# A change to a kernel

A Trainium2 kernel in raw Bass. Each change is traced through the code before it is run; then its result is given, and at the end why.

## The inputs

From the reference program:

~~~python
D_MODEL = 1024
BATCH = 1
SEQ = 512
DEPTH = 2
GRID_W = 64
CTX_LEN = 256
MIX_WIDTH = D_MODEL
NA_HEADS = 6
NA_HEAD_DIM = 64
NA_WIDTH = NA_HEADS * NA_HEAD_DIM
NA_WIN_H = 8
NA_WIN_W = 16
NA_QBLOCK = 16
NA_STRIP = NA_QBLOCK + NA_WIN_W
DIFF_HEADS = 4
DIFF_QK_DIM = 48
DIFF_V_DIM = 2 * DIFF_QK_DIM
DIFF_WIDTH = DIFF_HEADS * DIFF_V_DIM
DIFF_QBLOCK = 128
ROPE_BASE = 10000.0
CONV_WIDTH = MIX_WIDTH - NA_WIDTH - DIFF_WIDTH
CONV_TAPS = 31
COL_SPLITS = (NA_WIDTH, NA_WIDTH, DIFF_WIDTH, DIFF_WIDTH,
              NA_WIDTH, NA_WIDTH, DIFF_WIDTH, DIFF_WIDTH,
              CONV_WIDTH, CONV_WIDTH, CONV_WIDTH)
IN_COLS = 4 * NA_WIDTH + 4 * DIFF_WIDTH + 3 * CONV_WIDTH
EPS = 1e-6
NEG_INF = -1e30
CHUNK = 64
NORM_EPS = 1e-6
FFN_HALF = 0.5
D_FF = 2816
A_HEAD_DIM = 64
A_WIDTH = D_MODEL // 2
A_HEADS = A_WIDTH // A_HEAD_DIM
W_LORA = 64
A_LORA = 64
G_LORA = 128
GN_EPS = 64e-5
A_PROJ = 3 * A_WIDTH + W_LORA + A_LORA + G_LORA
B_WIDTH = D_MODEL // 2
B_BLOCKS = 8
def setup_inputs(seed=0):
    out = dict(first_inputs(seed))
    for name, value in second_inputs(seed + 1).items():
        if name != "x":
            out[name + "_2"] = value
    return out
def setup_inputs(seed=0):
    import zlib
    import numpy as np
    out = dict(_drawn_inputs(seed))
    spreads = {}
    factors = {'na_rpb': 8.0,
     'diff_lq1': 3.847,
     'diff_lk1': 3.18,
     'conv_b': 3.907,
     'conv_ln_b': 6.978,
     'l0_k_k_2': 34.151,
     'l0_k_a_2': 4.872,
     'l0_lnx_b_2': 5.23,
     'l0_gate_a_b_2': 8.0,
     'l0_gate_x_b_2': 8.0,
     'l0_ffn2_post_g_2': 3.397,
     'l1_ffn1_post_g_2': 3.596,
     'l1_ffn2_pre_g_2': 3.256,
     'l1_ffn2_post_g_2': 4.622,
     'l1_mix_post_g_2': 3.031}
    for name, (base, spread) in spreads.items():
        noise = np.random.default_rng([zlib.crc32(name.encode()), seed]).standard_normal(out[name].shape)
        drawn = base * np.exp(spread * noise) if base else spread * noise
        out[name] = __import__('jax').numpy.asarray(drawn.astype(out[name].dtype))
    for name, factor in factors.items():
        out[name] = (out[name] * factor).astype(out[name].dtype)
    return out
~~~

## The kernel

This version passes the check below. Parts that the changes do not touch are left out, as marked.

~~~python
import itertools
import math
from contextlib import ExitStack
import numpy as np
import concourse.bass as bass
from concourse import mybir
P = 128
D = 1024
DT = D // P
T = 512
TC = 256
TA = T + TC
# ... lines 13 to 23 left out
CONV_TOK = PAD + T + PAD + TC + PAD
CONV_OUT = T + PAD + TC
# ... lines 26 to 55 left out
    at, out = 0, {}
# ... lines 57 to 111 left out
    def sig(self, name, *event, by=1):
        if name not in self.sems:
            self.sems[name] = self.new("s_" + name)
        self.count[name] = self.count.get(name, 0) + by
        self.latest = (self.sems[name], self.count[name])
        if event:
            self.value[event] = self.latest
        return self.sems[name], by
    def also(self, *event):
        self.value[event] = self.latest
    def at(self, *event):
        return self.value[event] if self.final else (None, 0)
    def last(self):
        return self.latest
# ... lines 126 to 128 left out
    def wait_ge(self, sem, value):
        if self.final and self.reached.get(id(sem), 0) < value:
            self.reached[id(sem)] = value
            self.e.wait_ge(sem, value)
class Mute:
    def then_inc(self, sem, by):
        return self
# ... lines 136 to 140 left out
def build(nc, ins, out_dram):
# ... lines 142 to 145 left out
    ADD, SUB, MUL, MAX = ALU.add, ALU.subtract, ALU.mult, ALU.max
    ctx = ExitStack()
    with ctx:
# ... lines 149 to 151 left out
        sig, also, at, last = counts.sig, counts.also, counts.at, counts.last
        x_lat = sb("x_lat", [P, DT, T])
        x_ctx_at = nc.sbuf_base
        x_ctx = sb("x_ctx", [P, DT, TC])
# ... lines 156 to 161 left out
        sb("h_region", [P, 2 * DT * TA])
# ... lines 163 to 173 left out
        class Area:
            made = 0
            def __init__(self, start=None):
                self.at = work_at if start is None else start
                self.end = (h_at + 4 * 2 * DT * TA) if start is not None and start < work_at else work_at + 4 * WORK
# ... lines 179 to 188 left out
        h_hi, h_lo = area.take(DT, TA, dtype=f32r), area.take(DT, TA, dtype=f32r)
# ... lines 190 to 204 left out
        def spans(total):
            return [(0, T), (T, TA)] if total == TA else [(0, total)]
# ... lines 207 to 277 left out
        class Squares:
# ... lines 279 to 310 left out
            def added(self, q, e, s, j):
# ... lines 312 to 316 left out
                e.tensor_tensor(a, a, self.slot_of(s, j)[:, 0:c1 - c0], ADD).then_inc(
# ... lines 318 to 341 left out
        class Norm:
            def __init__(self, tag, total, gain, shift, x_event, place, on_pe):
                self.tag, self.total, self.gain, self.shift, self.x_event = tag, total, gain, shift, x_event
                sq = [place.take(T) for _ in range(2)]
                self.squares = Squares((tag, "x"), total, sq, place.take(TA), place.take(TA), 4, on_pe)
# ... lines 347 to 383 left out
            def lo(self, q, e, i):
# ... lines 385 to 387 left out
                e.scalar_tensor_tensor(h_lo[:, j, c0:c1], self.full[i % 3][:, 0:c1 - c0], self.shift(j, s),
                                       h_hi[:, j, c0:c1].bitcast(f32), ADD, SUB).then_inc(
# ... lines 390 to 435 left out
        class AddNormed:
# ... lines 437 to 444 left out
            def dve(self, q, e, s, j):
# ... lines 446 to 451 left out
                e.tensor_tensor(x, x, y, ADD).then_inc(*sig("x_new", self.tag, "x", s, j))
# ... lines 453 to 634 left out
        class ProjectOut:
# ... lines 636 to 678 left out
            def dve(self, q, e):
                for m in range(DT):
                    for n, _ in self.names[m]:
                        rest_of_weights(q, e, n, dve=True)
                    for s, (c0, c1) in enumerate(spans(self.total)):
# ... lines 684 to 688 left out
                        if self.add:
                            e.tensor_tensor(yy, yy, b, ADD).then_inc(*sig("evicted_dve", "evicted", u))
# ... lines 691 to 821 left out
        class Modulation:
# ... lines 823 to 858 left out
            def begin_dve(self, q, e):
# ... lines 860 to 863 left out
                for l in range(DEPTH):
# ... lines 865 to 868 left out
                    e.tensor_scalar(lam_col[:, 3:4], lam_col[:, 2:3], -1.0, -lam_init, MUL, ADD).then_inc(
# ... lines 870 to 875 left out
                for s in range(2):
                    e.tensor_tensor(mods[0][:, 0:16, s].rearrange("p (g c) -> p g c", g=4),
                                    banks[7].rearrange("p (c g m) -> p g c m", c=4, g=4)[:, :, :, s], b, ADD).then_inc(
# ... lines 879 to 883 left out
            def scale_dve(self, q, e, l):
                for s in range(2):
                    q.wait_ge(*last())
                    e.tensor_scalar(gs[l][:, :, s], mods[l][:, 8:16, s], 1.0, None, ADD).then_inc(*sig("mod_step"))
# ... lines 888 to 909 left out
            def third_dve(self, q, e, n):
# ... lines 911 to 915 left out
                for s in range(2):
                    out = mods[l][:, 8 * t:8 * t + 8, s].rearrange("p (g c) -> p g c", g=2)
                    e.tensor_tensor(out, v[:, 0:2, :, s], b, ADD).then_inc(*sig("mod_step"))
                    q.wait_ge(*last())
                    e.tensor_tensor(out, v[:, 2:4, :, s], out, ADD).then_inc(*sig("mod_step", "mod third", n))
# ... lines 921 to 932 left out
        class NaStage:
            KEYS = (0, GRID_W, 3 * GRID_W, 4 * GRID_W)
            TILES = ((0, 1), (4, 5), (5, 6), (2, 3))
            def __init__(self, l, total, place, mix, norm, mod):
                self.l, self.total, self.mix, self.tag, self.mod = l, total, mix, f"na{l}", mod
                self.norm = norm
                self.kT, self.qT, self.v = place.take(3, TA), place.take(3, TA), place.take(9, NA_W)
# ... lines 940 to 946 left out
                self.k_of = Project(names(0), P, norm, TA)
                self.v_of = ByColumns(Project(names(1), P, norm, TA), self.v, [self.s[n][:, 0, :] for n in range(2)])
                self.g_of = Project(names(5), P, norm, total)
                self.q_of = Project(names(4), P, norm, total)
                self.steps = [(p, b) for p in range(3) for b in range(5 if total == TA else 4)]
# ... lines 952 to 956 left out
            def st(self, k):
                return stat[:, 16 * (k % 4):16 * (k % 4) + 16]
# ... lines 959 to 980 left out
            def scores_pe(self, q, e, k):
# ... lines 982 to 984 left out
                for part in range(2):
                    for i in range(2):
                        h = slice(64 * i, 64 * i + 64)
                        if b < 4:
                            keys = (T, TA) if part else (self.KEYS[b], self.KEYS[b] + 256)
                            queries = slice(b * P, (b + 1) * P)
                        else:
                            keys, queries = (T, TA), slice(T + part * P, T + (part + 1) * P)
                        t = mm(e, self.bank(k, i)[:, 256 * part:256 * part + 256], self.qT[h, p, queries],
                               self.kT[h, p, keys[0]:keys[1]], True, True)
# ... lines 995 to 1049 left out
            def exp_act(self, q, e, k):
                p, b = self.steps[k]
                st = self.st(k)
                for i in range(2):
# ... lines 1054 to 1057 left out
                    for u in range(2):
# ... lines 1059 to 1061 left out
                        e.activation(s[:, c], src[:, c], ACT.Exp, bias=st[:, n:n + 1],
                                     accum_out=st[:, 8 + 2 * i + u:9 + 2 * i + u]).then_inc(
# ... lines 1064 to 1082 left out
            def max_dve(self, q, e, k):
                p, b = self.steps[k]
                st = self.st(k)
# ... lines 1086 to 1088 left out
                for i in range(2):
                    bank = self.bank(k, i)
                    if b < 4:
                        if k >= 3:
                            q.wait_ge(*at(self.tag, "turned", k - 3, i))
                        e.tensor_tensor_reduce(self.s[k % 3][:, i, 0:256], bank[:, 0:256],
                                               self.bias[p % 2][:, i, (0, 1, 1, 2)[b], :], 1.0, NEG, ADD, MAX,
                                               st[:, 2 * i:2 * i + 1]).then_inc(*sig("softmax"))
                        e.reduce_max(st[:, 2 * i + 1:2 * i + 2], bank[:, 256:512], X_AXIS).then_inc(*sig("softmax"))
                        q.wait_ge(*last())
                        e.tensor_scalar(st[:, 4 + 2 * i:5 + 2 * i], st[:, 2 * i:2 * i + 1], st[:, 2 * i + 1:2 * i + 2], -1.0,
                                        MAX, MUL).then_inc(*sig("softmax", self.tag, "max", k, i))
                    else:
                        e.reduce_max(st[:, 2 * i:2 * i + 2], bank.rearrange("p (u n) -> p u n", u=2), X_AXIS).then_inc(
                            *sig("softmax"))
                        q.wait_ge(*last())
                        e.tensor_scalar(st[:, 4 + 2 * i:6 + 2 * i], st[:, 2 * i:2 * i + 2], -1.0, None, MUL).then_inc(
                            *sig("softmax", self.tag, "max", k, i))
            def sums_dve(self, q, e, k):
                p, b = self.steps[k]
                st = self.st(k)
                q.wait_ge(*at(self.tag, "exp", k, 0))
                q.wait_ge(*at(self.tag, "exp", k, 1))
                if b < 4:
                    both = st[:, 8:12].rearrange("p (i u) -> p i u", i=2)
                    e.tensor_tensor(st[:, 0:2], both[:, :, 0], both[:, :, 1], ADD).then_inc(*sig("softmax"))
                    q.wait_ge(*last())
                    e.reciprocal(st[:, 12:14], st[:, 0:2]).then_inc(*sig("softmax"))
                else:
                    e.reciprocal(st[:, 12:16], st[:, 8:12]).then_inc(*sig("softmax"))
# ... lines 1119 to 1121 left out
                for n in range(2 if b < 4 else 4):
                    at4 = 2 * n if b < 4 else n
                    e.tensor_scalar(self.diag[k % 2][:, at4, :], ident, st[:, 12 + n:13 + n], None, MUL).then_inc(
                        *sig("softmax", self.tag, "diag", k))
            def out_dve(self, q, e, k):
# ... lines 1127 to 1133 left out
                else:
                    m = self.mix[:, p, T:TA]
                    e.tensor_tensor(m, banks[6][:, 0:TC], m, MUL).then_inc(*sig("na_out", self.tag, "out", k))
# ... lines 1137 to 1141 left out
            def pool(self, q, e):
                for p in range(2):
                    q.wait_ge(*at(self.norm.tag, "lo", (len(spans(TA))) * DT - 1))
# ... lines 1145 to 1149 left out
        class LateStage:
            def __init__(self, l, total, place, mix, norm, mod):
                self.l, self.total, self.mix, self.tag, self.mod = l, total, mix, f"late{l}", mod
                self.kd, self.qd = place.take(4, TA), place.take(4, TA)
# ... lines 1154 to 1163 left out
                self.k_of = Project(names(2), P, norm, TA)
                self.v_of = ToTokens(Project(names(3), P, norm, TA), self.v, self.raw)
# ... lines 1166 to 1168 left out
                self.p1, self.p2 = [place.take(TA) for _ in range(2)], [place.take(TA) for _ in range(2)]
                self.pt = [place.take(TA) for _ in range(2)]
# ... lines 1171 to 1174 left out
                two = total == TA
# ... lines 1176 to 1273 left out
            def rope_pool(self, q, e, project, name, dst):
                for n in project.pieces:
                    rest_of_weights(q, e, n)
                    for i, m, s in self.rotated(project):
                        if project.pieces[m] != n:
                            continue
                        d = dst[:, m, 0:T]
                        q.wait_ge(*at("evicted", project.group(m, s)))
                        e.tensor_tensor(d, self.raw[i % 2], C("cos"), MUL).then_inc(
                            *sig("rope", self.tag, name, "cos", i))
                        q.wait_ge(*last())
                        q.wait_ge(*at(self.tag, name, "sin", i))
                        e.tensor_tensor(d, d, self.tmp[i % 2], ADD).then_inc(
                            *sig("rope", self.tag, name, "rope", i))
            def keys(self, k):
                return TC if self.steps[k][1] >= 4 else TA
            def scores(self, k):
                return psum[:, 1536 * (k % 2):1536 * (k % 2) + 1536].rearrange("p (w n) -> p w n", w=2)
            def st(self, k):
                return stat[:, 16 * (k % 4):16 * (k % 4) + 16]
            def pe(self, q, e, drain):
                for project in self.conv_of:
                    project.pe(q, e)
                self.mod_pe(q, e, 1)
                self.rope_pe(q, e, self.k_of, "k")
                self.v_of.pe(q, e)
                self.mod_pe(q, e, 2)
                self.rope_pe(q, e, self.q_of, "q")
                gates = [(m, s) for m, s, *_ in self.g_of.each()]
                self.g_of.pe(q, e, lambda q, e, m, s: self.ln_pe(q, e, gates.index((m, s))))
                self.mod_pe(q, e, 3)
                for project in (self.k_of, self.g_of, self.q_of):
                    for m, s, c0, c1, u, bank in project.each():
                        q.wait_ge(*at("evicted", u))
                for name in "kq":
                    q.wait_ge(*at(self.tag, name, "rope", 3))
                for s, *_ in self.ln_parts():
                    q.wait_ge(*at(self.tag, "ln root", s))
                q.wait_ge(*at(self.tag, "q", "sin", 3))
                if self.mod is not None:
                    q.wait_ge(*at("mod third", 3))
                self.scores_pe(q, e, 0)
                for k in range(self.n + 4):
                    if 3 <= k < self.n + 3:
                        self.values_pe(q, e, k - 3)
                    if k >= 4:
                        self.back_pe(q, e, k - 4)
                    if 2 <= k < self.n + 2:
                        self.turn_pe(q, e, k - 2)
                    if k + 1 < self.n:
                        self.scores_pe(q, e, k + 1)
                    drain(q, e, k - self.n)
            def mod_pe(self, q, e, n):
                if self.mod is not None:
                    self.mod.turn_pe(q, e, banks[7], n)
            def mod_dve(self, q, e, n):
                if self.mod is not None:
                    self.mod.third_dve(q, e, n)
            def scores_pe(self, q, e, k):
                h_, i = self.steps[k]
                c = slice(i * P, (i + 1) * P)
                s = self.scores(k)
                if k >= 2:
                    q.wait_ge(*at(self.tag, "exp", k - 2, 1))
                local = self.keys(k) == TA
                for parts in zip((512, 0, 256), (256, 512, 0)) if local else ((0, 0),):
                    for w, a in enumerate(parts):
                        if w and local and a == 0:
                            q.wait_ge(*at(self.tag, "s shared", k))
                        r, keys = slice(64 * w, 64 * w + 64), a - 256 if a else T
                        t = mm(e, s[:, w, a:a + 256], self.qd[r, h_, c], self.kd[r, h_, keys:keys + 256], True, True)
                        if w == 0 and a == 512:
                            t.then_inc(*sig("diff_shared", self.tag, "s shared", k))
                t.then_inc(*sig("diff_scores", self.tag, "s", k))
            def turn_pe(self, q, e, k):
                p = self.p1[k % 2]
                q.wait_ge(*at(self.tag, "p", k))
                if k >= 2:
                    q.wait_ge(*at(self.tag, "fin", k - 2))
                if k:
                    q.wait_ge(*at(self.tag, "copied", k - 1, 0))
                for j in range(2):
                    t = turned(e, banks[7][:, j * P:(j + 1) * P], p[:, j * P:(j + 1) * P])
                t.then_inc(*sig("diff_turned", self.tag, "turned", k, 0))
                if self.keys(k) == TA:
                    if k:
                        q.wait_ge(*at(self.tag, "o", k - 1))
                    for j in range(4):
                        t = turned(e, banks[6][:, j * P:(j + 1) * P], p[:, (2 + j) * P:(3 + j) * P])
                    t.then_inc(*sig("diff_turned", self.tag, "turned", k, 1))
            def values_pe(self, q, e, k):
                h_, i = self.steps[k]
                n = self.keys(k) // P
                for half in range(n // 4 + 1):
                    q.wait_ge(*at(self.tag, "copied", k, half))
                if k:
                    q.wait_ge(*at(self.tag, "o", k - 1))
                for j in range(n):
                    t = mm(e, banks[6][:, 0:DF_V], self.pt[k % 2][:, j * P:(j + 1) * P],
                           self.v[:, 4 + j if j < 2 else j - 2, h_ * DF_V:(h_ + 1) * DF_V], j == 0, j == n - 1)
                t.then_inc(*sig("diff_values", self.tag, "values", k))
            def back_pe(self, q, e, k):
                q.wait_ge(*at(self.tag, "normed", k))
                if k + 1 < self.n:
                    q.wait_ge(*at(self.tag, "copied", k + 1, 0))
                if k:
                    q.wait_ge(*at(self.tag, "fin", k - 1))
                turned(e, banks[7][0:DF_V, 0:P], self.o_sb[k % 2]).then_inc(*sig("diff_back", self.tag, "back", k))
            def act(self, q, e, out_piece, drain):
                self.conv_act(q, e)
                self.rope_act(q, e, self.k_of, "k", self.kd)
                for i in (2, 3):
                    q.wait_ge(*at(self.tag, "k", "rot", i))
                    q.wait_ge(*at(self.tag, "k", "cos", i))
                self.v_of.act(q, e)
                self.rope_act(q, e, self.q_of, "q", self.qd)
                for g, (m, s, c0, c1, u, bank) in enumerate(self.g_of.each()):
                    round_weights(q, e, self.g_of.pieces[m])
                    q.wait_ge(*at("projected", u))
                    e.activation(self.mix[0:96, 3 + m, c0:c1], bank, ACT.Silu).then_inc(
                        *sig("evicted_act", "evicted", u))
                    self.ln_act(q, e, g)
                round_weights(q, e, out_piece)
                e.preload_act_table_set("natural_log_exp_and_others")
                for k in range(self.n + 3):
                    if k >= 3:
                        self.root_act(q, e, k - 3)
                    if 2 <= k < self.n + 2:
                        self.copy_act(q, e, k - 2)
                    if k < self.n:
                        self.exp_act(q, e, k)
                    drain(q, e, k - self.n)
            def root_act(self, q, e, k):
                st = self.st(k)
                q.wait_ge(*at(self.tag, "o", k))
                e.activation(self.o_sq, self.o_sb[k % 2], ACT.Square, accum_out=st[:, 9:10]).then_inc(*sig("diff_root"))
                q.wait_ge(*last())
                e.activation(st[:, 10:11], st[:, 9:10], ACT.Ln, scale=1.0 / DF_V, bias=eps).then_inc(*sig("diff_root"))
                q.wait_ge(*last())
                e.activation(st[:, 11:12], st[:, 10:11], ACT.Exp, scale=-0.5).then_inc(
                    *sig("diff_root", self.tag, "o root", k))
            def copy_act(self, q, e, k):
                if k >= 2:
                    q.wait_ge(*at(self.tag, "values", k - 2))
                q.wait_ge(*at(self.tag, "turned", k, 0))
                e.activation(self.pt[k % 2][:, 0:TC], banks[7][:, 0:TC], ACT.Copy).then_inc(
                    *sig("diff_copied", self.tag, "copied", k, 0))
                if self.keys(k) == TA:
                    q.wait_ge(*at(self.tag, "turned", k, 1))
                    e.activation(self.pt[k % 2][:, TC:TA], banks[6], ACT.Copy).then_inc(
                        *sig("diff_copied", self.tag, "copied", k, 1))
            def exp_act(self, q, e, k):
                st, n = self.st(k), self.keys(k)
                q.wait_ge(*at(self.tag, "max", k))
                if k >= 2:
                    q.wait_ge(*at(self.tag, "turned", k - 2, self.keys(k - 2) // TA))
                for w, p in enumerate((self.p1[k % 2], self.p2[k % 2])):
                    e.activation(p[:, 0:n], self.scores(k)[:, w, 0:n], ACT.Exp, bias=st[:, 2 + w:3 + w],
                                 accum_out=st[:, 4 + w:5 + w]).then_inc(
                        *sig("diff_exp", self.tag, "exp", k, w))
            def taps(self, q, e):
                for k in range(TAPS):
                    for m in range(2):
                        yy, uu = self.y[:, m, 0:self.n_y], self.u[:, m, k:k + self.n_y]
                        w = col(f"conv_w{self.l}", m * TAPS + k)
                        if k == 0:
                            e.tensor_scalar(yy, uu, w, col(f"conv_b{self.l}", m), MUL, ADD).then_inc(
                                *sig("taps", self.tag, "tap", m, 0))
                        else:
                            q.wait_ge(*at(self.tag, "tap", m, k - 1))
                            e.scalar_tensor_tensor(yy, uu, w, yy, MUL, ADD).then_inc(*sig("taps", self.tag, "tap", m, k))
                        yield
            def dve(self, q, e, drain):
                self.conv_dve(q, e)
                taps = self.taps(q, e)
                for _ in range(self.taps_at[0]):
                    next(taps, None)
                self.mod_dve(q, e, 1)
                for _ in range(self.taps_at[1]):
                    next(taps, None)
                some = lambda n: lambda i: [next(taps, None) for _ in range(n)]
                self.rope_dve(q, e, self.k_of, "k", some(self.taps_at[2]))
                self.v_of.dve(q, e, some(self.taps_at[3]))
                self.mod_dve(q, e, 2)
                self.rope_dve(q, e, self.q_of, "q", some(self.taps_at[4]))
                for _ in taps:
                    pass
                self.ln_dve(q, e)
                self.mod_dve(q, e, 3)
                self.ln_gated(q, e)
                for k in range(self.n + 4):
                    if 3 <= k < self.n + 3:
                        self.o_dve(q, e, k - 3)
                    if k >= 4:
                        self.fin_dve(q, e, k - 4)
                    if k < self.n:
                        self.max_dve(q, e, k)
                    if 1 <= k <= self.n:
                        self.combine_dve(q, e, k - 1)
                    if 3 <= k < self.n + 3:
                        self.norm_dve(q, e, k - 3)
                    drain(q, e, k - self.n)
            def o_dve(self, q, e, k):
                q.wait_ge(*at(self.tag, "values", k))
                if k >= 2:
                    q.wait_ge(*at(self.tag, "back", k - 2))
                e.tensor_scalar(self.o_sb[k % 2], banks[6][:, 0:DF_V], self.st(k)[:, 6:7], None, MUL).then_inc(
                    *sig("diff_o", self.tag, "o", k))
            def norm_dve(self, q, e, k):
                o = self.o_sb[k % 2]
                q.wait_ge(*at(self.tag, "o root", k))
                e.tensor_scalar(o, o, self.st(k)[:, 11:12], None, MUL).then_inc(*sig("diff_o", self.tag, "normed", k))
            def fin_dve(self, q, e, k):
                h_, i = self.steps[k]
                m = self.mix[0:DF_V, 3 + h_, i * P:(i + 1) * P]
                q.wait_ge(*at(self.tag, "back", k))
                e.scalar_tensor_tensor(m, banks[7][0:DF_V, 0:P], lam_cols[self.l][0:DF_V, 0:1], m, MUL, MUL).then_inc(
                    *sig("diff_fin", self.tag, "fin", k))
            def max_dve(self, q, e, k):
                st = self.st(k)
                q.wait_ge(*at(self.tag, "s", k))
# ... lines 1495 to 1509 stand in the diff
                        rest_of_weights(q, e, n)
                self.rope_pool(q, e, self.k_of, "k", self.kd)
                self.v_of.pool(q, e)
# ... lines 1513 to 1518 stand in the diff
            def ln_squares(self, s, w):
                return [self.ln_sq[m][:, 0:w] if s == 0 else self.ln_sq[1][:, m * TC:m * TC + w] for m in range(2)]
            def ln_root(self, s, w):
                return self.ln_sq[s][:, 0:w]
            def ln_pe(self, q, e, g):
                for s, c0, c1, w, a in self.ln_parts():
                    if g == self.ln_at["mean"]:
                        for m in range(2):
                            q.wait_ge(*at(self.tag, "tap", m, TAPS - 1))
                            if m == 0:
                                for t in self.v_of.all_turns()[-2:]:
                                    q.wait_ge(*at("turn evicted", t))
                            t = mm(e, banks[4 + s][:, 0:w], ones, self.y[:, m, a:a + w], m == 0, m == 1)
                        t.then_inc(*sig("ln_mm", self.tag, "ln mean", s))
                    if g == self.ln_at["sum"][s]:
                        q.wait_ge(*at(self.tag, "ln centred", s, 1))
                        for m in range(2):
                            q.wait_ge(*at(self.tag, "ln square", s, m))
                            mm(e, banks[4 + s][:, 0:w], ones, self.ln_squares(s, w)[m], m == 0, m == 1).then_inc(
                                *sig("ln_mm", self.tag, "ln sum", s, m))
            def ln_act(self, q, e, g):
                eps = const[:, CONSTS["eps"][0]:CONSTS["eps"][0] + 1]
                for s, c0, c1, w, a in self.ln_parts():
                    if g == self.ln_at["root"][s]:
                        rs = self.ln_root(s, w)
                        if s == 0:
                            e.preload_act_table_set("natural_log_exp_and_others")
                        q.wait_ge(*at(self.tag, "ln sum", s, 1))
                        e.activation(rs, banks[4 + s][:, 0:w], ACT.Ln, scale=1.0 / CONV_W, bias=eps).then_inc(
                            *sig("ln_act"))
                        q.wait_ge(*last())
                        e.activation(rs, rs, ACT.Exp, scale=-0.5).then_inc(*sig("ln_act", self.tag, "ln root", s))
                    if g == self.ln_at["square"][s]:
                        for m in range(2):
                            q.wait_ge(*at(self.tag, "ln centred", s, m))
                            if s:
                                q.wait_ge(*at(self.tag, "ln sum", 0, 1))
                            e.activation(self.ln_squares(s, w)[m], self.y[:, m, a:a + w], ACT.Square).then_inc(
                                *sig("ln_act", self.tag, "ln square", s, m))
                if g == self.ln_at["silu"]:
                    self.ln_silu(q, e)
            def ln_silu(self, q, e):
                for s, c0, c1, w, a in self.ln_parts():
                    for m in range(2):
                        yy = self.y[:, m, a:a + w]
                        q.wait_ge(*at(self.tag, "ln scaled", s, m))
                        e.activation(yy, yy, ACT.Silu, bias=col(f"ln_b{self.l}", m)).then_inc(
                            *sig("ln_act", self.tag, "ln silu", s, m))
            def ln_dve(self, q, e):
                for s, c0, c1, w, a in self.ln_parts():
                    q.wait_ge(*at(self.tag, "ln mean", s))
                    for m in range(2):
                        yy = self.y[:, m, a:a + w]
                        e.scalar_tensor_tensor(yy, banks[4 + s][:, 0:w], -1.0 / CONV_W, yy, MUL, ADD).then_inc(
                            *sig("ln_dve", self.tag, "ln centred", s, m))
                for s, c0, c1, w, a in self.ln_parts():
                    q.wait_ge(*at(self.tag, "ln root", s))
                    for m in range(2):
                        yy = self.y[:, m, a:a + w]
                        q.wait_ge(*at(self.tag, "ln centred", s, m))
                        e.scalar_tensor_tensor(yy, yy, col(f"ln_g{self.l}", m), self.ln_root(s, w), MUL, MUL).then_inc(
                            *sig("ln_dve", self.tag, "ln scaled", s, m))
            def ln_gated(self, q, e):
                for s, c0, c1, w, a in self.ln_parts():
                    for m in range(2):
                        mx = self.mix[:, 7 + m, c0:c1]
                        q.wait_ge(*at(self.tag, "ln silu", s, m))
                        e.tensor_tensor(mx, self.y[:, m, a:a + w], mx, MUL).then_inc(
                            *sig("ln_dve", self.tag, "ln gated"))
        class FirstLayer:
            LAST, EARLY = 6, (0, 1, 2, 3, 4, 5, 7, 8)
            def __init__(self, l, total, x_event, mod):
                self.l, self.total, self.mod, self.tag = l, total, mod, f"layer{l}"
                base = Area(mod_end)
                mix = base.take(9, TA)
                self.norm = Norm(self.tag, TA, lambda j, s: gs[l][:, j, s:s + 1], lambda j, s: mods[l][:, j, s:s + 1],
                                 x_event, Area(mod_end + 4 * 3 * TA), on_pe=l > 0)
                if l == 0:
                    first = Area(h_at)
                    here, there = [first.take(2 * D) for _ in range(6)], Area(base.at)
# ... lines 1599 to 1686 left out
        class EvenMixer:
# ... lines 1688 to 1794 left out
            def bank_free(self, q, *key):
# ... lines 1796 to 1802 left out
                keys, i = list(of), of[key] - n
                if i >= 0:
                    q.wait_ge(*at(self.tag, "left", *keys[i]))
# ... lines 1806 to 2274 left out
            def shift_dve(self, q, e, m):
                x = self.pa[:, RW_ORDER[m], 1:T + 1]
                q.wait_ge(*at(self.tag, "difference", m))
                e.scalar_tensor_tensor(x, self.tmp[m % 2], col("mu", RW_ORDER[m]), x, MUL, ADD).then_inc(
# ... lines 2279 to 2281 left out
            def early_dve(self, q, e, i):
# ... lines 2283 to 2288 left out
                if i in (10, 11):
                    rate = math.exp(-0.5)
                    for p in (0, 1) if i == 10 else (2, 3):
                        q.wait_ge(*at(self.tag, "left", "w", p))
                        q.wait_ge(*at(self.tag, "keep"))
                        e.tensor_tensor_scan(flat(self.wt[:, p]), flat(self.keep), flat(self.wt[:, p]), 0.0, MUL,
                                             ADD).then_inc(*sig("rwkv_dve"))
# ... lines 2296 to 2304 left out
                if i in (13, 15):
                    for p in (0, 1) if i == 13 else (2, 3):
# ... lines 2307 to 2309 left out
                        e.tensor_scalar(side, self.at_[:, p, :], -1.0, col("k_a", p), ADD, MUL).then_inc(
                            *sig("rwkv_dve"))
                        q.wait_ge(*last())
                        e.scalar_tensor_tensor(k, side, 1.0, k, ADD, MUL).then_inc(*sig("rwkv_dve", self.tag, "k", p))
# ... lines 2314 to 2351 left out
            def softplus_dve(self, q, e):
# ... lines 2353 to 2356 left out
                e.tensor_tensor(c8[:, 8:12], c8[:, 0:4], c8[:, 4:8], ADD).then_inc(*sig("rwkv_dve"))
# ... lines 2358 to 2372 left out
            def begin_dve(self, q, e, c):
# ... lines 2374 to 2385 left out
                for g in range(2):
# ... lines 2387 to 2393 left out
                    e.tensor_tensor(xs, xs, self.rep(ident, 4), ADD).then_inc(*sig("rwkv_dve"))
                    e.tensor_tensor(xts, xts, self.rep(ident, 4), ADD).then_inc(*sig("rwkv_dve", self.tag, "x", c, 0, g))
# ... lines 2396 to 2400 left out
            def levels_dve(self, q, e, c, beside):
                for n_l in range(1, 7):
                    size = 2 ** n_l
                    for g in range(2):
                        gs4 = slice(4 * g, 4 * g + 4)
                        q.wait_ge(*at(self.tag, "x", c, n_l - 1, g))
                        if n_l < 6:
                            xe = self.halves(self.x_m[:, gs4, :], size, 0)
                            q.wait_ge(*at(self.tag, "made", "xe", c, n_l, g))
                            e.tensor_tensor(xe, xe, self.packed(self.bank("xe", c, n_l, g), size), ADD).then_inc(
# ... lines 2411 to 2413 left out
                        e.tensor_tensor(xo, xo, self.packed(self.bank("xo", c, n_l, g), size), ADD).then_inc(
# ... lines 2415 to 2421 left out
            def centre_dve(self, q, e, c):
                q.wait_ge(*at(self.tag, "made", "mean", c))
                e.scalar_tensor_tensor(self.y_of(c), self.in_pairs(self.bank("mean", c)), -1.0 / HD, self.y_of(c), MUL,
                                       ADD).then_inc(*sig("rwkv_dve", self.tag, "left", "mean", c))
            def scale_dve(self, q, e, c):
# ... lines 2427 to 2430 left out
                for p in range(4):
                    q.wait_ge(*at(self.tag, "bonus added", p))
                    y = self.pa[:, 8 + p, cs]
                    e.scalar_tensor_tensor(y, y, col("lnx_g", p), self.pa[:, p, cs], MUL, ADD).then_inc(*sig("rwkv_dve"))
# ... lines 2435 to 2444 left out
            def state_dve(self, q, e, c):
                q.wait_ge(*at(self.tag, "state mid", c))
                q.wait_ge(*at(self.tag, "made", "state", c))
                e.tensor_tensor(self.state, self.state_mid,
                                self.bank("state", c)[:, 0:256].rearrange("p (a b) -> p a b", a=4), ADD).then_inc(
# ... lines 2450 to 2454 left out
            def rglru_dve(self, q, e):
                tm, xc, a_t, u_t = self.pa[:, 13, 1:T + 1], self.xc, self.a_t, self.u_t
                for p in range(4):
# ... lines 2458 to 2460 left out
                    e.tensor_scalar(xc, xb, col("rconv_w", 4 * p + 3), col("rconv_b", p), MUL, ADD).then_inc(
                        *sig("rglru_dve", self.tag, "conv", p))
                    yield
                    for k in range(3):
                        s = 3 - k
                        q.wait_ge(*at(self.tag, "conv", p))
                        e.scalar_tensor_tensor(xc[:, s:T], xb[:, 0:T - s], col("rconv_w", 4 * p + k), xc[:, s:T], MUL,
                                               ADD).then_inc(*sig("rglru_dve", self.tag, "conv", p))
# ... lines 2469 to 2481 left out
                    e.scalar_tensor_tensor(tm, xb, 1.0, tm, ADD, MUL).then_inc(*sig("rglru_dve", self.tag, "one less", p))
# ... lines 2483 to 2488 left out
                    e.tensor_tensor_scan(xb, a_t, u_t, 0.0, MUL, ADD).then_inc(*sig("rglru_dve", self.tag, "scan", p))
                    yield
                    q.wait_ge(*at(self.tag, "gb square", p))
                    e.tensor_scalar(tm, tm, 0.044715, 1.0, MUL, ADD).then_inc(*sig("rglru_dve", self.tag, "cubic", p))
# ... lines 2493 to 2497 left out
                    e.scalar_tensor_tensor(tm, tm, 1.0, gb, ADD, MUL).then_inc(*sig("rglru_dve", self.tag, "gelu", p))
# ... lines 2499 to 2502 left out
            def pool(self, q, e):
# ... lines 2504 to 2529 left out
                for c in range(NCH):
# ... lines 2531 to 2540 left out
                    if c == 0:
                        for p in range(4):
                            b = self.pa[:, p, 1:T + 1]
                            q.wait_ge(*at(self.tag, "left", "bonus", p))
                            e.tensor_scalar(b, b, col("lnx_b", p), None, ADD).then_inc(
# ... lines 2546 to 2552 left out
        class StickBreaking:
# ... lines 2554 to 2732 left out
            def scores_dve(self, q, e, h):
# ... lines 2734 to 2740 left out
                for j in (1, 0):
# ... lines 2742 to 2748 left out
                    e.tensor_tensor(a[:, P:], this[:, P:], self.below(h, j + 1), ADD).then_inc(
# ... lines 2750 to 2776 left out
        layer0 = FirstLayer(0, TA, lambda s, j: ("x in", s), mod)
# ... lines 2778 to 2786 left out
        def sync_program(q, e):
# ... lines 2788 to 2790 left out
            e.dma_start(x_ctx[:, :, :], ins["xt"][:, :, T:TA]).then_inc(*sig("x_ctx", "x in", 1, by=16))
# ... lines 2792 to 2840 left out
        for program in (sync_program, tensor_program, vector_program, scalar_program, gpsimd_program):
# ... lines 2842 to 2863 left out
        at, n = CONSTS[name]
# ... lines 2865 to 2903 left out
        at = np.clip(q - WIN_W // 2, 0, GRID_W - WIN_W)
# ... lines 2905 to 2908 left out
def lay_out(inp):
    f = np.float32
    I = {k: np.asarray(v) for k, v in inp.items()}
    arr = {}
    xt = np.concatenate([I["x"][0], I["ctx"][0]], 0).T
    arr["xt"] = xt.reshape(DT, P, TA).transpose(1, 0, 2)
    par = np.zeros((P, N_COLUMNS), f)
    def put(name, v, rows=P):
        at, n = COLUMNS[name]
# ... lines 2918 to 2933 left out
        for g, at in IN_PIECE.items():
# ... lines 2935 to 2987 left out
    at = 0
# ... lines 2989 to 3005 left out
~~~

## The check

Each version is built for the chip and then run in the instruction-level simulator with its race detector on. The run must end, and the outputs must be finite and agree with the reference within bounds. A version can fail by a data race, a semaphore race, a deadlock, NaN or inf, wrong values, a read of memory that it has not written, or a refusal by the build. The simulator fills memory that was never written with NaN and refuses most reads of bytes that still belong to an earlier tile.

## Change 1, to the kernel above

~~~diff
--- before.py
+++ after.py
@@ -1495,15 +1495,17 @@
                 e.reduce_max(st[:, 2:4], self.scores(k)[:, :, 0:self.keys(k)], X_AXIS, negate=True).then_inc(
                     *sig("softmax", self.tag, "max", k))
             def combine_dve(self, q, e, k):
-                st, n = self.st(k), self.keys(k)
-                p1, p2 = self.p1[k % 2][:, 0:n], self.p2[k % 2][:, 0:n]
+                st = self.st(k)
                 q.wait_ge(*at(self.tag, "exp", k, 1))
                 e.reciprocal(st[:, 6:8], st[:, 4:6]).then_inc(*sig("softmax"))
                 q.wait_ge(*last())
                 e.scalar_tensor_tensor(st[:, 8:9], st[:, 4:5], lam_cols[self.l][:, 3:4], st[:, 7:8], MUL, MUL).then_inc(
-                    *sig("softmax"))
-                q.wait_ge(*last())
-                e.scalar_tensor_tensor(p1, p2, st[:, 8:9], p1, MUL, ADD).then_inc(*sig("softmax", self.tag, "p", k))
+                    *sig("softmax", self.tag, "factor", k))
+            def combine_pool(self, q, e, k):
+                st, n = self.st(k), self.keys(k)
+                p1, p2 = self.p1[k % 2][:, 0:n], self.p2[k % 2][:, 0:n]
+                q.wait_ge(*at(self.tag, "factor", k))
+                e.scalar_tensor_tensor(p1, p2, st[:, 8:9], p1, MUL, ADD).then_inc(*sig("diff_p", self.tag, "p", k))
             def pool(self, q, e, out_piece):
                 for project in self.conv_of:
                     for n in project.pieces:
@@ -1513,6 +1515,8 @@
                 self.rope_pool(q, e, self.q_of, "q", self.qd)
                 for n in self.g_of.pieces + [out_piece]:
                     rest_of_weights(q, e, n)
+                for k in range(self.n):
+                    self.combine_pool(q, e, k)
             def ln_parts(self):
                 for s, (c0, c1) in enumerate(spans(self.total)):
                     yield s, c0, c1, c1 - c0, 0 if c0 == 0 else T + PAD
~~~

### Trace

1. The diff, in order.
 - `combine_dve` loses the slices `p1`, `p2`, a `q.wait_ge(*last())` and the closing `scalar_tensor_tensor`. Its write of `st[:, 8:9]` now signals `"factor", k` on semaphore `softmax`.
 - A new `combine_pool` waits for `"factor", k`, computes `p1 = p2 * st[:, 8:9] + p1`, and signals `"p", k` on a new semaphore `diff_p`.
 - `pool` gains `for k in range(self.n): self.combine_pool(q, e, k)` after the last `rest_of_weights`.

2. Does the factor exist before Pool reads it? DVE waits `"exp", k, 1`, writes `st[:, 6:8]`, waits `last()`, then writes `st[:, 8:9]` with the increment attached to that instruction. The removed `last()` guarded the DVE read of `st[:, 8:9]`; that read left DVE, and Pool's wait on `"factor"` replaces it.

3. Are `p1` and `p2` complete when Pool reads them? `exp_act` signals `diff_exp` for w = 0, then w = 1. DVE waits for the second before the factor, so Pool is ordered behind both ACT writes through `"factor"`. The Trainium skill states that the ACT queue is strict FIFO, and the count of the second increment includes the first.

4. Can ACT overwrite `p1` or `p2` under Pool? At k = 0 and 1 the two buffers are used for the first time in the stage. At k = 2, `exp_act` waits `"turned", 0, ...`, and `turn_pe(0)` begins with `q.wait_ge(*at(self.tag, "p", 0))`. That event now fires on Pool's completion, which covers its read of `p2[0]` and write of `p1[0]`. A middle trip, k = 9, waits for turned 7, hence p 7. The last trip has the same form.

5. Can `st` be recycled too early? `st(k)` repeats every four steps. `st[:, 8:9]` for k = 4 is written in DVE iteration 5. `o_dve(0)` runs in iteration 3 and waits `"values", 0`, which follows copied 0, turned 0 and p 0. Pool's read of slot 0 is therefore over. ACT's `st[:, 9:12]` writes touch other columns.

6. Did PE lose an ordering that the old `"p"` on `softmax` carried? `combine_dve(k)` stands in iteration k + 1 after `o_dve(k - 2)`, `fin_dve(k - 3)` and `max_dve(k + 1)`. The factor is issued at that same point on the FIFO DVE queue, and Pool forwards it. PE's wait on `diff_p` still reaches those predecessors. The explicit waits on `fin`, `o` and `copied` in `turn_pe` remain as well.

7. Are the semaphores sound? `diff_p` is incremented only by this Pool instruction, once per k, in layer order. The printed `softmax` signals are all DVE instructions, one fewer per step here. `sig` counts afresh and `at` resolves by event, so `max` and `diag` waits shift with it. `reached` is keyed by semaphore and elides only counts equal to or lower than one already waited for.

8. Does the loop close on itself? First trips: scores 0, max 0, exp 0, factor 0 (DVE iteration 1, after max 1), Pool p 0, PE turn 0 in iteration 2. PE issued scores 1 in iteration 0, so max 1 is served. Middle, PE iteration 9: turn 7 needs factor 7 in DVE iteration 8, preceded by `o_dve(5)` and `fin_dve(4)`, which need values 5 and back 4 from PE iteration 8. At the end, p n-1 feeds turn n-1 in PE iteration n + 1. No cycle arises.

9. Does the loop need Pool work now queued behind p n-1? Rope, the conv, key, value, query and gate pieces, and `out_piece` all precede the new loop. Remaining exposure is `drain(q, e, k - self.n)`: if it needs another Pool-rounded weight at negative argument, a cycle could form. The drain bodies are left out, so no fault is shown.

10. Are the operands legal on Pool? All three, and the output, are SBUF: `p1`, `p2` from `place.take(TA)`, `st` from `stat`, used as activation biases and accumulators. No PSUM operand appears, which is the skill's bar for GPSIMD. The pointer scalar form is printed on Pool in `e.tensor_scalar(b, b, col("lnx_b", p), None, ADD)`. For the fused two-input form on Pool the Trainium skill does not say, so this stays a residual risk.

11. Are Pool neighbours safe? Consecutive trips alternate `p1[0]`, `p1[1]`. The trip at k + 2 follows exp k + 2, turned k and p k, so no core reads another's pending output.

12. After the loop, `fin_dve(n - 1)` waits back n-1, which follows p n-1, so later DVE reuse of `p2` stays ordered. The riskiest access, Pool's read of `p2` against exp k + 2, is closed by `turn_pe`'s wait on `"p", k`. Residual risks are the Pool opcode and the unseen drain. The forecast is a pass.

Verdict before the run: it passes the check (chance of passing: 74 in 100).

### Result

The version was refused by the build.

~~~text
ValueError: I-26707: Engine Pool is invalid for TensorScalarPtr instruction. Must be DVE. A scalar_tensor_tensor runs only on the Vector engine (DVE), and the compiler refuses the program. Use nc.vector.scalar_tensor_tensor
  line 2841, in gpsimd_program: stage.pool(q, e)
  line 1680, in pool: self.late.pool(q, e, self.out.names[0][0][0])
  line 1519, in pool: self.combine_pool(q, e, k)
  line 1508, in combine_pool: e.scalar_tensor_tensor(p1, p2, st[:, 8:9], p1, MUL, ADD).then_inc(*sig("diff_p", self.tag, "p", k))
~~~

## Trying a fix

The build refuses the `scalar_tensor_tensor` at line 1508 of `combine_pool`: it lowers to `TensorScalarPtr`, which must be on DVE, and `e` is Pool there. The change set this off by moving the instruction out of `combine_dve` unchanged; step 10 left that form as a risk only. A repair has to supply the same `p2 * st[:, 8:9] + p1` in forms that Pool takes. `e.tensor_scalar` with a column operand and `e.tensor_tensor` both stand in printed Pool code. So the product goes in place into `p2`, which nothing printed reads afterwards, and the sum into `p1`, with a wait between them. Only the sum may carry `"p", k`. Moving the fused form back to DVE would undo the change. The other printed line in `combine_pool` that Pool executes is a wait, and `rope_pool` has no fused form.

~~~diff
--- before.py
+++ after.py
@@ -1506,5 +1506,7 @@
                 p1, p2 = self.p1[k % 2][:, 0:n], self.p2[k % 2][:, 0:n]
                 q.wait_ge(*at(self.tag, "factor", k))
-                e.scalar_tensor_tensor(p1, p2, st[:, 8:9], p1, MUL, ADD).then_inc(*sig("diff_p", self.tag, "p", k))
+                e.tensor_scalar(p2, p2, st[:, 8:9], None, MUL).then_inc(*sig("diff_p"))
+                q.wait_ge(*last())
+                e.tensor_tensor(p1, p2, p1, ADD).then_inc(*sig("diff_p", self.tag, "p", k))
             def pool(self, q, e, out_piece):
                 for project in self.conv_of:
~~~

Pool now runs only two forms printed on it elsewhere. The wait orders the sum behind the product, and `diff_p` rises by two per step, so `"p", k` resolves to 2(k + 1) within a stage that starts at zero. The new write of `p2` ends before `"p", k`, which gates exp k + 2 through `turned`. Any change in rounding is small. The left-out `drain` bodies and Pool work after `late.pool` could still hide a deadlock; a pass is likelier. Chance of passing: 82 in 100.

The patched version passed the check.

The run confirms that the build takes the `tensor_scalar` and `tensor_tensor` pair on Pool, and that the unseen `drain` bodies caused no deadlock in the check; it was not run on a chip. The patch cures the fault for the check and keeps the combine on Pool. It gives up the single fused instruction, with one more Pool instruction and wait per step. That the product may overwrite `p2` rests in part on left-out lines, where a later reader of the old values could stand; the check, in which the outputs agreed with the reference, showed none.

## Why change 1 failed

The fault is only the engine on which the moved instruction is issued. The deciding rule comes from the build's message: the fused two-tensor form belongs to the Vector engine, and the engine is checked while the program is emitted, before any wait or count can matter. Before the change the same line stood in `combine_dve`, where its engine made it legal.

On a chip. The build refuses this version, so no program exists and nothing reaches a chip.

The trace in hindsight. Step 10 went wrong. It asked about legality on Pool, settled the memory question, then took "The pointer scalar form is printed on Pool in `e.tensor_scalar(b, b, col("lnx_b", p), None, ADD)`" as partial support and left the fused form as "a residual risk". A pointer scalar with one tensor input is a different form from one with two tensor inputs: the build accepts the first on Pool and refuses the second. The forecast of a pass in step 12 fell with it.

The kernel hinted at the answer. Every printed `scalar_tensor_tensor` of the version before the change, apart from the one in `lo`, whose caller is left out, stands in vector code such as `fin_dve`, `taps`, `ln_dve` and `rglru_dve`, while printed Pool compute uses `tensor_tensor` (`rope_pool`) and `tensor_scalar`. That pattern is a warning, not a rule; the rule comes from the message.

Step 11 holds: consecutive trips use different buffers, and for the trip at k + 2 it rests on the `"p"` to `"turned"` to `exp_act` chain of step 4. The patched version keeps that chain, since its sum carries `"p"`. The deadlock that step 9 left open did not occur in it.

To carry over. When a change moves an instruction from the Vector engine to Pool, check that exact instruction form against the engines the builder accepts: a `scalar_tensor_tensor` is refused on Pool, even where `tensor_scalar` with a pointer scalar and `tensor_tensor` are accepted there.
